# A change to a kernel

A Trainium2 kernel in raw Bass. Each change is traced through the code before it is run; then its result is given, and at the end why.

## The inputs

From the reference program:

~~~python
D_MODEL = 1024
BATCH = 1
SEQ = 256
DEPTH = 1
CHUNK = 64
RNN_WIDTH = 1024
RNN_BLOCKS = 16
RNN_BLOCK_DIM = RNN_WIDTH // RNN_BLOCKS
CONV_WIDTH = 4
LRU_C = 8.0
FOX_HEADS = 16
FOX_HEAD_DIM = 64
FOX_WIDTH = FOX_HEADS * FOX_HEAD_DIM
QUERY_BLOCK = 128
N_BRANCHES = 2
IN_COLS = 2 * RNN_WIDTH + 3 * FOX_WIDTH + FOX_HEADS + N_BRANCHES * D_MODEL
N_EXPERTS = 32
TOP_K = 4
D_FF = 1024
SWIGLU_LIMIT = 7.0
SWIGLU_ALPHA = 1.702
RMS_EPS = 1e-6
kernel_name = "hybrid_rglru_fox_moe_block"
_drawn_inputs = setup_inputs
def setup_inputs(seed: int = 0) -> dict:
    key = jax.random.key(seed)
    ks = jax.random.split(key, 24)
    f32 = jnp.float32
    nrm = lambda k, shape, scale: jax.random.normal(k, shape, f32) * scale
    u = jax.random.uniform(ks[9], (RNN_WIDTH,), f32, 0.9, 0.999)
    sig_l = u ** (1.0 / LRU_C)
    lru_lambda = jnp.log(sig_l) - jnp.log1p(-sig_l)
    return {
        "x": nrm(ks[0], (BATCH, SEQ, D_MODEL), 1.0),
        "g_mix": 1.0 + nrm(ks[1], (D_MODEL,), 0.02),
        "w_in": nrm(ks[2], (D_MODEL, IN_COLS), D_MODEL ** -0.5),
        "conv_w": nrm(ks[3], (CONV_WIDTH, RNN_WIDTH), CONV_WIDTH ** -0.5),
        "conv_b": nrm(ks[4], (RNN_WIDTH,), 0.01),
        "w_rg": nrm(ks[5], (RNN_BLOCKS, RNN_BLOCK_DIM, RNN_BLOCK_DIM), RNN_BLOCK_DIM ** -0.5),
        "b_rg": nrm(ks[6], (RNN_WIDTH,), 0.01),
        "w_ig": nrm(ks[7], (RNN_BLOCKS, RNN_BLOCK_DIM, RNN_BLOCK_DIM), RNN_BLOCK_DIM ** -0.5),
        "b_ig": nrm(ks[8], (RNN_WIDTH,), 0.01),
        "lru_lambda": lru_lambda,
        "b_f": 2.0 + nrm(ks[10], (FOX_HEADS,), 0.1),
        "w_lru_out": nrm(ks[11], (RNN_WIDTH, D_MODEL), RNN_WIDTH ** -0.5),
        "w_fox_out": nrm(ks[12], (FOX_WIDTH, D_MODEL), FOX_WIDTH ** -0.5),
        "w_o": nrm(ks[13], (D_MODEL, D_MODEL), D_MODEL ** -0.5),
        "g_ffn": 1.0 + nrm(ks[14], (D_MODEL,), 0.02),
        "w_router": nrm(ks[15], (D_MODEL, N_EXPERTS), D_MODEL ** -0.5),
        "b_router": nrm(ks[16], (N_EXPERTS,), 0.01),
        "w_gate_up": nrm(ks[17], (N_EXPERTS, D_MODEL, 2 * D_FF), D_MODEL ** -0.5),
        "b_gate_up": nrm(ks[18], (N_EXPERTS, 2 * D_FF), 0.01),
        "w_down": nrm(ks[19], (N_EXPERTS, D_FF, D_MODEL), D_FF ** -0.5),
        "b_down": nrm(ks[20], (N_EXPERTS, D_MODEL), 0.01),
        "g_final": 1.0 + nrm(ks[21], (D_MODEL,), 0.02),
    }
def setup_inputs(seed=0):
    import zlib
    import numpy as np
    out = dict(_drawn_inputs(seed))
    spreads = {}
    factors = {'b_rg': 26.616, 'b_ig': 25.74, 'b_gate_up': 8.0, 'b_down': 8.0, 'g_final': 20.972}
    for name, (base, spread) in spreads.items():
        noise = np.random.default_rng([zlib.crc32(name.encode()), seed]).standard_normal(out[name].shape)
        drawn = base * np.exp(spread * noise) if base else spread * noise
        out[name] = __import__('jax').numpy.asarray(drawn.astype(out[name].dtype))
    for name, factor in factors.items():
        out[name] = (out[name] * factor).astype(out[name].dtype)
    return out
~~~

## The kernel

This version passes the check below. Parts that the changes do not touch are left out, as marked.

~~~python
import math
from contextlib import ExitStack
import numpy as np
import concourse.bass as bass
from concourse import mybir
F32 = mybir.dt.float32
F32R = mybir.dt.float32r
I32 = mybir.dt.int32
ALU = mybir.AluOpType
ACT = mybir.ActivationFunctionType
AX = mybir.AxisListType
P = 128
S, D = 256, 1024
TT = S // P
KT = D // P
HEADS, HD = 16, 64
N_EXP, TOP_K, FF = 32, 4, 1024
CONV = 4
RMS_EPS = 1e-6
LRU_C = 8.0
LIMIT, ALPHA = 7.0, 1.702
MASKED = -1e30
BIG = 3.0e38
CC = 256
CHUNK = 2048
MIX_RING = 5
SLOTS = 64
ROUNDS = S // SLOTS
PAIRS = N_EXP // 2
GU_CHUNKS, DN_CHUNKS = KT, KT // 2
EXP_CHUNKS = GU_CHUNKS + DN_CHUNKS
ALL_CHUNKS = N_EXP * EXP_CHUNKS
C_LRU, C_K, C_Q, C_V, C_LG, C_GL, C_GF, C_WL, C_WF, C_WO = (4 * i for i in range(10))
MIX_CHUNKS = 40
W_IN_COL = {C_LRU: 0, C_K: 3072, C_Q: 2048, C_V: 4096, C_LG: 1024, C_GL: 5136, C_GF: 6160}
F_COL = 5120
assert MIX_CHUNKS % MIX_RING == 0
def together(e0):
    return [(e, c) for lo, hi in ((0, GU_CHUNKS), (GU_CHUNKS, EXP_CHUNKS)) for e in (e0, e0 + 1) for c in range(lo, hi)]
ORDER = together(0) + [(e, c) for e in range(2, N_EXP - 2) for c in range(EXP_CHUNKS)] + together(N_EXP - 2)
PLACE = {ec: q for q, ec in enumerate(ORDER)}
SCRATCH = 1024
N_PLACES = 24
PAIR_AT = [0, 2, 4, 6, 8, 10, 20, 22, 12, 14, 16, 18]
# ... lines 45 to 52 stand in the diff
    for turn, h in enumerate(range(N_PLACES + SINGLES, QUAD_FROM, 2)):
        loads.append((h, 2, PAIR_AT[(turn + SINGLES // 2) % len(PAIR_AT)]))
    for turn, h in enumerate(range(QUAD_FROM, ALL_CHUNKS, 4)):
        p = QUAD_AT[turn % len(QUAD_AT)]
        if h < QUAD_TO:
            loads.append((h, 4, p))
        elif h < ALL_CHUNKS - 2 * DN_CHUNKS:
            loads += [(h, 2, p), (h + 2, 2, p + 2)]
# ... lines 61 to 81 stand in the diff
                 w_lru_out, w_fox_out, w_o, g_ffn, w_router, b_router, w_gate_up, b_gate_up,
                 w_down, b_down, g_final, out):
    ctx = ExitStack()
    with ctx:
        def sb(name, shape, dt=F32):
            return ctx.enter_context(nc.sbuf_tensor(name, shape, dt))
        def bank(name):
            return ctx.enter_context(nc.psum_tensor(name, [P, 512], F32))
        def sem(name):
            return ctx.enter_context(nc.semaphore(name))
        def alias(name, shape, dt, at):
            return nc.alloc_sbuf_tensor_at(name, shape, dt, offset=at)
        BUF = 4 * CHUNK
        PADDED = 4 * KT * (S + CONV - 1)
        slab_bytes = 26 * BUF + PADDED
        sb("slab", [P, slab_bytes // 4])
        where = [nc.sbuf_base - slab_bytes]
        def take(n=BUF):
            at = where[0]
            where[0] += n
            return at
        def room(name, n):
            sb(name, [P, n // 4])
            return nc.sbuf_base - n
        in_order = ["spare", "spare2", "spare3", "spare4", "spare5", "spare6", "spare7", "lg", "k", "v", "q", "att", "xc", "mix2",
                    "mix3", "whi0", "r", "i", "whi1", "mix4", "mix0", "hl", "mix1", "lp"]
        place_at = [take(PADDED if n == "lp" else BUF) for n in in_order]
        at = dict(zip(in_order, place_at))
        mix_at = [at[f"mix{i}"] for i in range(MIX_RING)]
        mix = [alias(f"mix{i}", [P, CHUNK], F32, at) for i, at in enumerate(mix_at)]
        whi_at = [at[f"whi{i}"] for i in range(2)]
        w_hi = [alias(f"w_hi{i}", [P, KT, CC], F32R, at) for i, at in enumerate(whi_at)]
        w_lo = [alias(f"w_lo{i}", [P, KT, CC], F32R, at) for i, at in enumerate(mix_at)]
        k_at, lg_at, q_at, v_at, hl_at, xc_at, lp_at = (at[n] for n in ("k", "lg", "q", "v", "hl", "xc", "lp"))
        hh_at, x_at = take(), take()
        x_sb = alias("x_sb", [P, TT, D], F32, x_at)
        hT_hi = alias("hT_hi", [P, KT, S], F32R, hh_at)
# ... lines 119 to 123 left out
        I = alias("I", [P, KT, S], F32, i_at)
# ... lines 125 to 137 left out
        bias = [alias(f"bias{i}", [P, 3 * P], F32, b) for i, b in enumerate((bias_at, probs_at + 2 * 4 * 2 * 3 * P))]
# ... lines 139 to 170 left out
        assert [place_at[p] for p in FIRST] == [at[n] for n in (
# ... lines 172 to 174 left out
        slot = [alias(f"slot{i}", [P, CHUNK], F32, p) for i, p in enumerate(place_at)]
        pairs = {i: alias(f"pair{i}", [P, 2 * CHUNK], F32, place_at[i]) for i in sorted({p for _, n, p in LOADS if n == 2})}
        quads = {i: alias(f"quad{i}", [P, 4 * CHUNK], F32, place_at[i]) for i in QUAD_AT}
        spill = 8
        yo = slot[YO_PLACE].rearrange("p (t d) -> p t d", t=TT)
        h2T_mid, h2T_tail = (alias(n, [P, 2, S], F32, gl_at + 4 * 512 * i) for i, n in enumerate(("h2T_mid", "h2T_tail")))
# ... lines 181 to 186 left out
        gfin_b = slot[GFIN_PLACE][:, 0:D]
        junk = [slot[GFIN_PLACE][:, D:2 * D], yo[:, 1, :]]
# ... lines 189 to 202 left out
        route_at = room("route", sum(4 * TT * w for _, w in widths))
        lg, rep, top8, msk, expw = (alias(n, [P, TT, w], F32, route_at + 4 * TT * sum(x for _, x in widths[:i]))
                                    for i, (n, w) in enumerate(widths))
# ... lines 206 to 212 left out
        nothing = stat[:, 68:69]
        pj = [bank("pj0"), bank("pj1")]
        acc_pair = [ctx.enter_context(nc.psum_tensor(n, [P, 1024], F32)) for n in ("s", "pt")]
        ps, (pt, po) = ([both[:, 0:512], both[:, 512:1024]] for both in acc_pair)
        ga, gb = bank("ga"), bank("gb")
        ob = [po, ga]
        gate_banks = [ps, [ga, gb]]
        v_banks = [[pj[0], po], [pj[1], gb]]
        xT_bank = [ps[0], ps[1], pt, po]
        acc = [[ps[0], ps[1]], [pt, po]]
        out_banks = [[pt, po], pj]
        sig_first, sig = ps[0], pj[0]
        quarter_bank = [ga, gb, ps[0], ps[1]]
        pos_at = [bank[:, 256:256 + N_EXP] for bank in (ga, pj[1])]
        mix_loaded = [sem(f"mix{i}_loaded") for i in range(MIX_RING)]
        loaded = [sem(f"slot{i}_loaded") for i in range(N_PLACES)]
        x_loaded = [sem(f"x{t}_loaded") for t in range(TT)]
        rows_loaded, gatew_loaded, small_loaded, late_loaded = (
            sem(n) for n in ("rows_loaded", "gatew_loaded", "small_loaded", "late_loaded"))
# ... lines 232 to 255 left out
        sumsq2, sumsq2_ready, rms2, combT_psum, combT_ready, h2T_psum, h2T_ready, router_psum, neg_top, exp_top, mask_ready, pos_psum = (
            sem(n) for n in ("sumsq2", "sumsq2_ready", "rms2", "combT_psum", "combT_ready", "h2T_psum", "h2T_ready", "router_psum", "neg_top",
# ... lines 258 to 264 left out
        selw_transposed, selwt_ready, act_transposed, actT_ready, y_ready, scattered = (
            sem(n) for n in ("selw_transposed", "selwt_ready", "act_transposed", "actT_ready", "y_ready",
# ... lines 267 to 279 left out
                pair, half = divmod(c - g, 2)
                col = W_IN_COL[g] + pair * 2 * CC
                return w_in[half * D // 2:(half + 1) * D // 2, col:col + 2 * CC].rearrange("(k p) n -> p k n", p=P)
            if g == C_WO:
                half, pair = divmod(c - g, 2)
                return w_o[half * D // 2:(half + 1) * D // 2, pair * 2 * CC:(pair + 1) * 2 * CC].rearrange("(k p) n -> p k n", p=P)
            if g in W_IN_COL:
                w, col = w_in, W_IN_COL[g] + (c - g) * CC
            else:
                w, col = {C_WL: w_lru_out, C_WF: w_fox_out, C_WO: w_o}[g], (c - g) * CC
            return w[:, col:col + CC].rearrange("(k p) n -> p k n", p=P)
        @block.sync
        def _(sp):
            for t in range(TT):
                sp.dma_start(x_sb[:, t, :], x[0, t * P:(t + 1) * P, :]).then_inc(x_loaded[t], 16)
            def load_src(e, c, n):
                if c < GU_CHUNKS:
                    rows, i0 = w_gate_up[bass.ds(e, 1), c // 4 * 4 * P:(c // 4 + 1) * 4 * P, :], c % 4
                else:
                    j, i0 = divmod(c - GU_CHUNKS, 2)
                    rows = w_down[bass.ds(e, 1), 4 * j * P:4 * (j + 1) * P, :]
                return rows.rearrange("e (p i) n -> p (e i n)", i=4)[:, i0 * CHUNK:(i0 + n) * CHUNK]
            free_after = {mix_at[i]: (lambda c=MIX_CHUNKS - MIX_RING + i: sp.wait_ge(chunk_done, c + 1)) for i in range(MIX_RING)}
            for name in ("spare", "spare2", "spare3", "spare4", "spare5", "spare6", "spare7"):
                free_after[at[name]] = lambda: None
            free_after[lg_at] = lambda: sp.wait_ge(ylru_ready, 1)
            free_after[k_at] = lambda: sp.wait_ge(s_psum, HEADS)
            free_after[probs_at] = lambda: sp.wait_ge(o_psum, HEADS)
            free_after[v_at] = lambda: sp.wait_ge(o_psum, HEADS)
            free_after[q_at] = lambda: (sp.wait_ge(o_hi_ready, 2), sp.wait_ge(o_lo_ready, 2))
            free_after[hl_at] = lambda: sp.wait_ge(chunk_done, C_WF + 4)
            free_after[lp_at] = lambda: sp.wait_ge(merged_ready, 5)
            free_after[xc_at] = lambda: (sp.wait_ge(m_hi_ready, 5), sp.wait_ge(m_lo_ready, 5))
            free_after[whi_at[0]] = lambda: sp.wait_ge(chunk_done, MIX_CHUNKS - 1)
            def load_expert(load):
                h, n, p = LOADS[load]
                e, c = ORDER[h]
                if AFTER[load] < 0:
# ... lines 318 to 329 stand in the diff
                sp.dma_start(bias[head % 2][:, :], decay_rows[head:head + 1, :].broadcast_to([P, 3 * P])).then_inc(bias_loaded[head % 2], 16)
            for c in range(MIX_CHUNKS):
                if c == 4:
                    sp.wait_ge(preset, 2)
                    sp.dma_start(wf[:, :, 0:HEADS], w_in[:, F_COL:F_COL + HEADS].rearrange("(k p) n -> p k n", p=P)).then_inc(small_loaded, 16)
                    sp.dma_start(bf[:, :], b_f.rearrange("(h a) -> h a", a=1)).then_inc(small_loaded, 16)
                    sp.dma_start(wr[:, :, :].rearrange("p (m i) n -> p m (i n)", i=4),
                                 w_router.rearrange("(m p i) n -> p m (i n)", p=P, i=4)).then_inc(small_loaded, 16)
                    sp.dma_start(brt[:, :], b_router.rearrange("(a n) -> a n", a=1).broadcast_to([P, N_EXP])).then_inc(small_loaded, 16)
                if c in EARLY:
                    load_expert(EARLY[c])
                if c >= MIX_RING:
                    sp.wait_ge(chunk_done, c - MIX_RING + 1)
                if c == 0:
                    for part, landed in enumerate((first_front, mix_loaded[0])):
                        ks = slice(part * KT // 2, (part + 1) * KT // 2)
                        sp.dma_start(mix[0].rearrange("p (k n) -> p k n", k=KT)[:, ks, :], mixer_chunk_src(0)[:, ks, :]).then_inc(landed, 16)
                    continue
                sp.dma_start(mix[c % MIX_RING].rearrange("p (k n) -> p k n", k=KT // 2 if c // 4 * 4 in (C_V, C_WO) else KT),
                             mixer_chunk_src(c)).then_inc(mix_loaded[c % MIX_RING], 16)
                if c == C_V + 3:
                    sp.wait_ge(cum_ready, 1)
                    sp.dma_start(decay_rows[:, 0:P], fz[:, 3, 0:P]).then_inc(decay_stored, 16)
                    sp.dma_start(decay_rows[:, P:], fz[:, 3, :]).then_inc(decay_stored, 16)
                    sp.wait_ge(decay_stored, 32)
                    load_bias(0)
                    load_bias(1)
                elif C_V + 5 <= c < C_V + 3 + HEADS:
                    load_bias(c - (C_V + 3))
                if c == 7:
                    for w, first in ((w_rg, 0), (w_ig, 1)):
                        heads = w.rearrange("(j two) i o -> two i j o", two=2)
                        for h in range(2):
                            o0 = HD * ((first + h) % 2)
                            sp.dma_start(gate_w[HD * h:HD * h + HD, :, o0:o0 + HD], heads[h]).then_inc(gatew_loaded, 16)
            load_expert(len(EARLY))
            sp.wait_ge(logits_ready, HEADS)
            for q in range(4):
                sp.dma_start(bgu[q * N_EXP:(q + 1) * N_EXP, :], b_gate_up[:, q * 512:(q + 1) * 512]).then_inc(late_loaded, 16)
            def load_halves(load, part):
                h, _, p = LOADS[load]
                cols = slice(part * CHUNK // 2, (part + 1) * CHUNK // 2)
                sp.dma_start(pairs[p][:, :].rearrange("p (c x) -> p c x", c=2)[:, :, cols],
                             load_src(*ORDER[h], 2).rearrange("p (c x) -> p c x", c=2)[:, :, cols]).then_inc(loaded[p], 16)
            for load in range(len(EARLY) + 1, BY_HALVES[0]):
                if place_at[LOADS[load][2]] == at["mix2"]:
                    sp.wait_ge(chunk_done, C_WO + 2)
                    load_halves(BY_HALVES[0], 0)
                load_expert(load)
            sp.wait_ge(half_chunk, 3)
            load_halves(BY_HALVES[2], 0)
            sp.wait_ge(chunk_done, MIX_CHUNKS)
            load_halves(BY_HALVES[0], 1)
            load_halves(BY_HALVES[2], 1)
            for load in range(BY_HALVES[-1] + 1, len(LOADS) - 1):
                if load == BDN_LOAD:
                    sp.wait_ge(selw_ready, 1)
                    for g in range(4):
                        sp.dma_start(bdn[g * N_EXP:(g + 1) * N_EXP, :], b_down[:, g * CC:(g + 1) * CC]).then_inc(late_loaded, 16)
                load_expert(load)
            h, _, p = LOADS[-1]
            sp.wait_ge(chunk_done, MIX_CHUNKS + AFTER[-1] + 1)
            for part, landed in enumerate((loaded[p], end_loaded)):
                cols = slice(part * CHUNK // 2, (part + 1) * CHUNK // 2)
                sp.dma_start(slot[p][:, cols], load_src(*ORDER[h], 1)[:, cols]).then_inc(landed, 16)
# ... lines 395 to 398 left out
            with sp.If(over > 0):
                sp.wait_ge(chunk_done, MIX_CHUNKS + ALL_CHUNKS)
                with sp.Fori(1, ROUNDS) as r:
                    with sp.Fori(0, N_EXP) as e:
                        for c in range(EXP_CHUNKS):
                            sp.wait_ge(chunk_done, r * ALL_CHUNKS + e * EXP_CHUNKS + (MIX_CHUNKS + c - EXP_CHUNKS + 1))
                            sp.dma_start(slot[spill + c][:, :], load_src(e, c, 1)).then_inc(loaded[spill + c], 16)
            sp.end_ifs()
            for n, (t, h) in enumerate(((0, 0), (0, 1), (1, 0))):
# ... lines 408 to 412 left out
        def _(g):
# ... lines 414 to 442 left out
            g.tensor_tensor(w_lo[0][:, KT // 2:, :], mix[0][:, CHUNK // 2:].rearrange("p (k n) -> p k n", k=KT // 2),
# ... lines 444 to 457 left out
        def _(act):
# ... lines 459 to 524 left out
            for part, ready in enumerate((second_hi_front, hi_ready)):
# ... lines 526 to 540 left out
            for c in range(KT):
# ... lines 542 to 555 left out
                for j in (c, c + 1):
                    act.wait_ge(gates_psum, j + 1)
                    for gates, b_at, first in ((R, V_BRG, 0), (I, V_BIG, 1)):
                        for h in range(2):
                            o0, rows_h = HD * ((first + h) % 2), slice(HD * h, HD * h + HD)
# ... lines 561 to 564 left out
            for s in range(HEADS + 2):
# ... lines 566 to 574 left out
                if s < HEADS:
                    act.wait_ge(logits_ready, s + 1)
                    for q, (lo, hi) in enumerate(((0, P), (P, 3 * P))):
# ... lines 578 to 659 left out
            def sigmoid_of(n, to=sig):
                act.wait_ge(gate_ready, n + 1)
                act.activation(to[:, :], gate, ACT.Sigmoid, scale=ALPHA).then_inc(sig_ready, 1)
            def actT_copy(n, to=actT, src=pj[0]):
                act.wait_ge(act_transposed, n + 1)
                act.activation(to, src[:, :].rearrange("p (j h s) -> p j h s", h=2, s=SLOTS), ACT.Identity).then_inc(actT_ready, 1)
            def selWT_copy(p, src=pj[1]):
                act.wait_ge(selw_transposed, p + 1)
                act.activation(selWT, src[:, :].rearrange("p (i n) -> p i n", i=2), ACT.Identity).then_inc(selwt_ready, 1)
            def Y_copy(n, chunks=None):
                act.wait_ge(chunk_done, n * EXP_CHUNKS + (MIX_CHUNKS + EXP_CHUNKS) if chunks is None else chunks)
# ... lines 671 to 690 left out
            for n in range(2, N_EXP - 1):
# ... lines 692 to 702 left out
                if n == COMB_AT:
                    act.wait_ge(combT_psum, 1)
                    act.activation(combT, pj[1][:, 0:S], ACT.Identity).then_inc(combT_ready, 1)
# ... lines 706 to 713 left out
            with act.If(over > 0):
                with act.Fori(1, ROUNDS) as r:
                    with act.Fori(0, PAIRS) as p:
# ... lines 717 to 727 left out
            act.end_ifs()
# ... lines 729 to 747 left out
        def _(dve):
# ... lines 749 to 803 left out
            def taps(c, first, last):
                dve.wait_ge(tap_ready, 2 * c + 2)
                for i in range(first, last + 1):
# ... lines 807 to 875 left out
            for s in range(HEADS + 2):
                if 1 <= s <= HEADS:
# ... lines 878 to 880 left out
                    for q, (lo, hi) in enumerate(((0, P), (P, 3 * P))):
# ... lines 882 to 888 left out
                if s < HEADS:
                    dve.wait_ge(bias_masked, s + 1)
                    dve.wait_ge(s_psum, s + 1)
                    link(v.tensor_tensor(L[:, s % 2, :], ps[s % 2][:, 0:3 * P], bias[s % 2][:, :], ALU.add))
# ... lines 893 to 960 left out
            def build_onehot(p):
                v.tensor_copy(onehot[:, :, :].rearrange("p (i h) s -> p i h s", i=2),
                              half_pick[:, bass.ds(p * 2, 2), :].unsqueeze(3).broadcast_to([P, 2, 2, SLOTS])).then_inc(onehot_ready, 1)
# ... lines 964 to 967 left out
            def add_residual(pair, t):
                return v.tensor_tensor(strips(pair, t).rearrange("q i n -> q n i"),
                                       x_sb[:, t, pair * 512:(pair + 1) * 512].rearrange("q (n i) -> q n i", i=4),
                                       out_banks[pair][t][:, :].rearrange("q (n i) -> q n i", i=4), ALU.add)
            dve.wait_ge(chunk_done, C_WO + 3)
            for t in range(TT):
                add_residual(0, t).then_inc(dve_evac, 1)
            def add_last(t):
                add_residual(1, t).then_inc(x2_last, 1)
# ... lines 977 to 1039 left out
            def build_sel_at(p, marks):
                v.tensor_tensor(sel, iota[:, :, :].unsqueeze(1).broadcast_to([P, TT, 2, SLOTS]),
                                pos[:, :, bass.ds(p * 2, 2)].unsqueeze(3).broadcast_to([P, TT, 2, SLOTS]),
# ... lines 1043 to 1046 left out
            def weigh_sel_at(p, marks):
                wide = [P, 2, 2, SLOTS]
                halves = [selW[:, t, :, :].rearrange("p i (u s) -> p i u s", u=2) for t in range(TT)]
                for t in range(TT):
                    v.tensor_tensor(halves[t], iota[:, :, :].unsqueeze(1).broadcast_to(wide),
                                    pos[:, t, bass.ds(p * 2, 2)].unsqueeze(2).unsqueeze(3).broadcast_to(wide),
                                    ALU.is_equal).then_inc(marked, 1)
                dve.wait_ge(marked, marks + 3)
                for t in range(TT):
                    ins = v.tensor_tensor(halves[t], halves[t],
                                          comb[:, t, bass.ds(p * 2, 2)].unsqueeze(2).unsqueeze(3).broadcast_to(wide), ALU.mult)
# ... lines 1058 to 1063 left out
            def glu_of(n, chunks=None, sig=sig):
                dve.wait_ge(chunk_done, n * EXP_CHUNKS + (MIX_CHUNKS + GU_CHUNKS) if chunks is None else chunks)
# ... lines 1066 to 1095 left out
            for n in range(N_EXP):
# ... lines 1097 to 1101 left out
                if n % 2 and p < PAIRS:
# ... lines 1103 to 1107 left out
                    dve.wait_ge(chunk_done, n * EXP_CHUNKS + (MIX_CHUNKS + GU_CHUNKS + 1))
# ... lines 1109 to 1114 left out
            with dve.If(over > 0):
                with dve.Fori(1, ROUNDS) as r:
# ... lines 1117 to 1119 left out
                    with dve.Fori(0, PAIRS) as p:
# ... lines 1121 to 1123 left out
                        dve.wait_ge(chunk_done, n * EXP_CHUNKS + MIX_CHUNKS)
# ... lines 1125 to 1131 left out
            dve.end_ifs()
# ... lines 1133 to 1156 left out
        def _(pe):
            mm = nc.tensor.matmul
            pe.wait_ge(ident_ready, 1)
            def stay_awake(count, to=pj[1]):
                for _ in range(count):
                    mm(to[:, 0:P], ident[:, :], ident[:, :], start=True, stop=True)
            stay_awake(8)
            pe.wait_ge(norm_loaded, 16)
            nc.tensor.transpose(gb[:, 0:KT], rows[V_GMIX:V_GMIX + KT, :], ident[0:KT, 0:KT]).then_inc(vec_psum, 1)
            stay_awake(8)
# ... lines 1167 to 1186 left out
            def v_chunk(c):
# ... lines 1188 to 1196 left out
                for t in range(TT):
                    for m in range(KT // 2):
# ... lines 1199 to 1201 left out
                        for n, (w, x_) in enumerate(((w_hi[b], hT_hi), (w_hi[b], hT_lo), (w_lo[r], hT_hi))):
# ... lines 1203 to 1206 left out
            def chunk(c):
# ... lines 1208 to 1213 left out
                for a, k in [(a, k) for a in range(2) for k in range(KT)]:
                    if a == 0 and k == KT // 2:
                        pe.wait_ge(lo_back_ready, c)
                    for n, (w, x_) in enumerate(((w_hi[b], a_hi), (w_hi[b], a_lo), (w_lo[r], a_hi))):
                        to = gb[:, 0:S] if c == C_WF + 3 and a else pj[b][:, a * S:(a + 1) * S]
                        last = mm(to, w[:, k, a * P:(a + 1) * P], x_[:, k, :], start=(k == 0 and n == 0), stop=(k == KT - 1 and n == 2))
# ... lines 1220 to 1222 left out
            def out_slice(c, t, m):
                half, pair = divmod(c - C_WO, 2)
                k, b, r = half * KT // 2 + m, c % 2, c % MIX_RING
                for n, (w, x_) in enumerate(((w_hi[b], y_hi), (w_hi[b], y_lo), (w_lo[r], y_hi))):
# ... lines 1227 to 1247 left out
            def first_chunk():
                front, rear = range(0, KT // 2), range(KT // 2, KT)
                def product(w, x_, k, first=False, end=False):
                    for a in range(2):
                        last = mm((pj[0], gb)[a][:, 0:S], w[0][:, k, a * P:(a + 1) * P], x_[:, k, :], start=first, stop=end)
# ... lines 1253 to 1256 left out
                for k in front:
                    if k % 2 == 0:
                        if k:
                            stay_awake(1, pj[1])
                        pe.wait_ge(hT_hi_ready, k // 2 + 1)
                    product(w_hi, hT_hi, k, first=(k == 0))
# ... lines 1263 to 1314 left out
            for s in range(HEADS + 2):
                if s < HEADS and s % 2 == 0:
# ... lines 1317 to 1323 left out
                    for q, (c0, n) in enumerate(((0, P), (P, 2 * P))):
                        for h in range(2):
                            r0 = HD * h
                            last = mm(ps[h][:, c0:c0 + n], Q[r0:r0 + HD, j, q * P:(q + 1) * P], K[r0:r0 + HD, j, 0:n],
# ... lines 1328 to 1369 left out
                        last = nc.tensor.transpose(acc[c // 2][c % 2][:, j * S + t * P:j * S + (t + 1) * P],
                                                   x2[:, t, (2 * c + j) * P:(2 * c + j + 1) * P], ident[:, :])
                last.then_inc(h2T_psum, 1)
            def route(c, t):
                for k in (2 * c, 2 * c + 1):
                    last = mm((ga, gb)[t][:, 0:N_EXP], h2T_at(k)[:, t * P:(t + 1) * P], wr[:, k, :], start=(k == 0),
                              stop=(k == KT - 1))
                return last
            def last_chunk():
                pe.wait_ge(hi_ready, MIX_CHUNKS - 1)
                pe.wait_ge(lo_front_ready, MIX_CHUNKS)
                for t in range(TT):
                    for m in range(KT // 2):
                        if t == 0 and m == KT // 4:
                            pe.wait_ge(lo_back_ready, MIX_CHUNKS - 1)
                        if t == 1 and m == 0:
                            x2_transpose(0)
                            x2_transpose(1)
                        if t == 1 and m == 1:
                            x2_transpose(2, (0,))
                            x2_transpose(3, (0,))
                        if t == 1 and m == KT // 2 - 1:
                            pe.wait_ge(h2T_ready, 2)
                            route(0, 0)
                            route(1, 0)
                            pe.wait_ge(h2T_ready, 3)
                            route(2, 0)
                            pe.wait_ge(h2T_last, 1)
                            route(3, 0).then_inc(router_psum, 1)
                        last = out_slice(MIX_CHUNKS - 1, t, m)
                        if m == (KT // 2 - 1, KT // 4 - 1)[t]:
                            last.then_inc(half_chunk, 1)
                last.then_inc(chunk_done, 1)
            for c in range(3):
                out_chunk(C_WO + c)
            pe.wait_ge(wr_ready, 1)
            pe.wait_ge(ri_ready, 4 * KT)
# ... lines 1407 to 1412 stand in the diff
            pe.wait_ge(mask_ready, 1)
            mm(pos_at[0], tri, msk[:, 0, :], start=True, stop=True).then_inc(pos_psum, 1)
            mm(pos_at[1], ones, msk[:, 0, :], start=True, stop=False)
            pe.wait_ge(h2T_ready, 4)
            route(2, 1)
            pe.wait_ge(h2T_last, 2)
            route(3, 1).then_inc(router_psum, 1)
            def transpose_max():
                pe.wait_ge(maxp_ready, 1)
                nc.tensor.transpose(po[0:1, 0:P], stat[:, 36:37], ident[:, :]).then_inc(maxT_psum, 1)
            def add_residual(t, h):
                mm(acc[t][h][:, :], ident[:, :], as_read(x2)[:, t, h, :, :].rearrange("q i n -> q n i"), start=False, stop=True,
                   skip_group_check=True)
            def gather_half(b):
                for k in range(b * KT // 2, (b + 1) * KT // 2):
                    for t in range(TT):
                        last = mm((ga, gb)[b][:, k % 4 * P:(k % 4 + 1) * P], x2[:, t, k * P:(k + 1) * P], sel[:, t, :, :],
                                  start=(t == 0), stop=(t == TT - 1))
                last.then_inc(gathered, 1)
            def gate_up_bias(i, start=True):
                for b in range(2):
                    half = slice(b * 2 * N_EXP, (b + 1) * 2 * N_EXP)
                    mm(pj[b][:, :], onehot[half, 2 * i:2 * i + 2, :].rearrange("p h s -> p (h s)"), bgu[half, :], start=start,
                       stop=False, skip_group_check=not start)
            def gate_up(i, chunk_at, first=False, rear=None, between=None):
                if not first:
                    gate_up_bias(i)
                for c in range(GU_CHUNKS):
                    w = chunk_at(c)
                    if between:
                        between(c)
                    if first and c == 3:
                        gather_tile(2, 1)
                        gather_tile(3, 1)
                    if first and c % 4 < 2:
                        pe.wait_ge(first_by_act, c // 2 + c % 2 + 1)
                    elif first and c % 2 == 0:
                        pe.wait_ge(first_by_dve, c // 4 + 1)
                    if first and c == 2:
                        pe.wait_ge(late_loaded, 64)
# ... lines 1453 to 1456 left out
                    for q in range(4):
                        h = SLOTS * (q % 2)
                        last = mm(pj[q // 2][h:h + SLOTS, :], hg[:, c, i, :], w[:, q * 512:(q + 1) * 512],
                                  start=(first and c == 0), stop=(c == GU_CHUNKS - 1), skip_group_check=first)
                    last.then_inc(chunk_done, 1)
            def transpose_selW(to=pj[1]):
                for i in range(2):
                    for t in range(TT):
                        last = nc.tensor.transpose(to[:, (i * TT + t) * P:(i * TT + t + 1) * P], selW[:, t, i, :], ident[:, :])
                last.then_inc(selw_transposed, 1)
            def transpose_act(to=pj[0]):
                for j in range(4):
                    last = nc.tensor.transpose(to[:, j * P:(j + 1) * P],
                                               up.rearrange("p (r i) -> p i r", i=4)[:, j, :], ident[:, :])
                last.then_inc(act_transposed, 1)
            def transpose_comb():
                for t in range(TT):
                    for g in range(4):
                        last = mm(pj[1][g * N_EXP:(g + 1) * N_EXP, t * P:(t + 1) * P], comb[:, t, :], ident[:, :], start=True, stop=True)
                last.then_inc(combT_psum, 1)
            def add_down_bias():
                for step in range(2):
                    for t, g in ((0, step), (0, step + 2), (1, 1 - step), (1, 3 - step)):
                        rows_g = slice(g * N_EXP, (g + 1) * N_EXP)
                        mm(acc[t][g // 2][:, g % 2 * CC:(g % 2 + 1) * CC], combT[rows_g, t * P:(t + 1) * P], bdn[rows_g, :],
                           start=False, stop=True, skip_group_check=True).then_inc(combT_psum, 1)
                    pe.wait_ge(combT_psum, 5 + 4 * step)
            def down(i, chunk_at, actT=actT, to=gb, which=range(DN_CHUNKS), second_half=None):
                for c in which:
                    w = chunk_at(GU_CHUNKS + c)
                    for a in range(2):
                        f = 2 * c + a
                        if second_half and f == KT - 1:
                            second_half()
                        for q in range(2):
                            h = SLOTS * q
                            last = mm(to[h:h + SLOTS, :], actT[:, f % 4, f // 4, :],
                                      w[:, a * D + q * 512:a * D + (q + 1) * 512], start=(f == 0), stop=(f == KT - 1))
                    last.then_inc(chunk_done, 1)
            def scatter(i, t, first=False, Y=Y, signal=None):
                for q in range(2):
                    h = SLOTS * q
                    last = mm(acc[t][q][:, :], selWT[h:h + SLOTS, i, t * P:(t + 1) * P], Y[h:h + SLOTS, :],
                              start=first, stop=True, skip_group_check=True)
# ... lines 1501 to 1519 left out
            def chunk_of(n, c):
                h = PLACE[n, c]
                load = LOAD_OF[h]
                if h == LOADS[load][0] and load not in BY_HALVES[1::2]:
                    pe.wait_ge(loaded[PLACE_OF[h]], 16 * COUNT[load])
                first, n_halves, p = LOADS[load]
                if load in BY_HALVES:
                    side = (load - BY_HALVES[0]) % 2
                    return pairs[p - side][:, bass.ts(side, CHUNK)]
                return {1: slot, 2: pairs, 4: quads}[n_halves][p][:, bass.ts(h - first, CHUNK)]
# ... lines 1530 to 1537 left out
            gate_up(0, lambda c: chunk_of(0, c), first=True)
# ... lines 1539 to 1542 left out
            pe.wait_ge(up_ready, 1)
            gate_up(1, lambda c: chunk_of(1, c), between=early_transposes)
            pe.wait_ge(actT_ready, 1)
            down(0, lambda c: chunk_of(0, c), actT_first)
            pe.wait_ge(act_ready, 2)
            transpose_act()
            pe.wait_ge(y_ready, 1)
            gather_half(1)
            pe.wait_ge(selwt_ready, 1)
            for t in range(TT):
                scatter(0, t, True)
            pe.wait_ge(actT_ready, 2)
            pe.wait_ge(hgb_ready, 1)
            down(1, lambda c: chunk_of(1, c))
            def up_to_act(p, i, n, chunk_at, last=False):
                if i == 0:
                    pe.wait_ge(hga_ready, p)
                    pe.wait_ge(onehot_ready, p + 1)
                else:
                    pe.wait_ge(selwt_ready, p + 1)
                gate_up(i, chunk_at, rear=p if i == 0 else None)
                if not last:
                    if i == 0:
                        pe.wait_ge(sel_ready, p + 2)
                    else:
                        pe.wait_ge(y_ready, n)
                    gather_half(i)
                if i == 0:
                    pe.wait_ge(selw_ready, p + 1)
                    pe.wait_ge(up_ready, n + 1)
                    transpose_selW(ga if last else pj[1])
                pe.wait_ge(y_ready, n)
                scatter(1 - i, 0)
                pe.wait_ge(act_ready, n + 1)
                transpose_act(gb if last else pj[0])
                scatter(1 - i, 1)
            def before_down(p, i, n):
                pe.wait_ge(actT_ready, n + 1)
# ... lines 1581 to 1620 stand in the diff
            pe.wait_ge(selwt_ready, PAIRS)
            down(0, lambda c: chunk_of(N_EXP - 2, c), actT_late, which=range(0, 2))
            pe.wait_ge(act_ready, N_EXP)
            transpose_act()
            down(0, lambda c: chunk_of(N_EXP - 2, c), actT_late, which=range(2, 4))
            pe.wait_ge(actT_ready, N_EXP)
            down(1, lambda c: chunk_of(N_EXP - 1, c), to=ga, which=range(0, 1))
            pe.wait_ge(y_ready, N_EXP - 1)
            scatter(0, 0)
            down(1, lambda c: chunk_of(N_EXP - 1, c), to=ga, which=range(1, DN_CHUNKS), second_half=lambda: pe.wait_ge(end_loaded, 16))
            scatter(0, 1)
            over = pe.value_load(flag_i[0:1, 0:1], min_val=0, max_val=1)
            pe.wait_ge(y_ready, N_EXP)
            for t in range(TT):
                scatter(1, t, Y=Y_last, signal=bank_done)
            with pe.If(over > 0):
                with pe.Fori(1, ROUNDS) as r:
                    with pe.Fori(0, PAIRS) as p:
                        pair = r * PAIRS + p
                        pe.wait_ge(sel_ready, pair + 1)
                        gather_half(0)
                        gather_half(1)
                        pe.wait_ge(hga_ready, pair)
                        pe.wait_ge(hgb_ready, pair)
                        pe.wait_ge(onehot_ready, pair + 1)
                        for i in range(2):
                            n = r * N_EXP + p * 2 + i
                            def chunk_at(c):
                                pe.wait_ge(loaded[spill + c], n * 16 + 16 * (TOTAL[spill + c] - N_EXP + 1))
                                return slot[spill + c][:, :]
                            gate_up(i, chunk_at)
                            pe.wait_ge(act_ready, n + 1)
                            if i == 0:
                                pe.wait_ge(selw_ready, pair + 1)
                                transpose_selW()
                            transpose_act()
                            pe.wait_ge(actT_ready, n + 1)
                            pe.wait_ge(selwt_ready, pair + 1)
                            down(i, chunk_at)
# ... lines 1660 to 1662 left out
            pe.end_ifs()
_INS = ["x", "g_mix", "w_in", "conv_w", "conv_b", "w_rg", "b_rg", "w_ig", "b_ig", "lru_lambda", "b_f", "w_lru_out",
        "w_fox_out", "w_o", "g_ffn", "w_router", "b_router", "w_gate_up", "b_gate_up", "w_down", "b_down", "g_final"]
def kernel(**inputs):
# ... lines 1667 to 1670 left out
    for name in _INS:
        a = np.ascontiguousarray(inputs[name])
        arrays[f"in_{name}"] = a
        args.append(nc.dram_tensor(f"in_{name}", a.shape, mybir.dt.from_np(a.dtype), kind="ExternalInput").ap())
# ... lines 1675 to 1678 left out
~~~

## The check

Each version is built for the chip and then run in the instruction-level simulator with its race detector on. The run must end, and the outputs must be finite and agree with the reference within bounds. A version can fail by a data race, a semaphore race, a deadlock, NaN or inf, wrong values, a read of memory that it has not written, or a refusal by the build. The simulator fills memory that was never written with NaN and refuses most reads of bytes that still belong to an earlier tile.

## Change 1, to the kernel above

~~~diff
--- before.py
+++ after.py
@@ -45,8 +45,7 @@
 SINGLES = 12
 QUAD_AT = [0, 4, 8, 20, 12, 16]
 FIRST = [p + i for p in PAIR_AT for i in range(2)]
-COMB_AT = 8
-RESIDUAL_AT = 6
+COMB_AT = 14
 QUAD_FROM, QUAD_TO = EXP_CHUNKS * 8, EXP_CHUNKS * (N_EXP - 4)
 def plan():
     loads = [(h, 1, FIRST[h % N_PLACES]) for h in range(N_PLACES + SINGLES)]
@@ -61,21 +60,26 @@
         else:
             loads += [(h + m, 1, p + m) for m in range(4)]
     return loads
-LOOPED = range(QUAD_FROM // (2 * EXP_CHUNKS) + 1, QUAD_TO // (2 * EXP_CHUNKS))
+LOOPED = range(1, 14)
+IN_TURNS = range(2 * EXP_CHUNKS * LOOPED[0], 2 * EXP_CHUNKS * (LOOPED[-1] + 1))
 LOADS = plan()
 BY_HALVES = range(N_PLACES - 4, N_PLACES)
-AFTER, COUNT, LOAD_OF, PLACE_OF, TOTAL = [], [], {}, {}, [0] * N_PLACES
+AFTER, COUNT, SIGNAL, LOAD_OF, PLACE_OF, TOTAL = [], [], [], {}, {}, [0] * N_PLACES
 _last = {}
 for _i, (_h, _n, _p) in enumerate(LOADS):
     AFTER.append(max((_last.get(_p + _m, -1) for _m in range(_n))))
-    TOTAL[_p] += 1 if _i not in BY_HALVES else 2 * (_i in BY_HALVES[::2])
-    COUNT.append(TOTAL[_p])
+    if _h in IN_TURNS:
+        SIGNAL.append((QUAD_AT[(_h - IN_TURNS[0]) // 4 % len(QUAD_AT)], _n))
+    else:
+        SIGNAL.append((_p, 1 if _i not in BY_HALVES else 2 * (_i in BY_HALVES[::2])))
+    TOTAL[SIGNAL[-1][0]] += SIGNAL[-1][1]
+    COUNT.append(TOTAL[SIGNAL[-1][0]])
     for _m in range(_n):
         _last[_p + _m] = _h + _m
         LOAD_OF[_h + _m], PLACE_OF[_h + _m] = _i, _p + _m
 EARLY = {12: 0, 14: 1, 16: 2, 18: 3, 20: 4, 22: 5, 24: 6, 29: 7, 33: 8, 36: 9, 37: 10, 38: 11}
 GFIN_PLACE, YO_PLACE = 0, 4
-BDN_LOAD = next(i for i, (h, _, _) in enumerate(LOADS) if h >= 6 * EXP_CHUNKS)
+BDN_LOAD = next(i for i, (h, _, _) in enumerate(LOADS) if h >= 11 * EXP_CHUNKS)
 NVEC = 72
 V_GMIX, V_CONVW, V_CONVB, V_BRG, V_BIG, V_LAM, V_GFFN = 0, 8, 40, 48, 56, 64, 72
 def hybrid_block(nc, x, g_mix, w_in, conv_w, conv_b, w_rg, b_rg, w_ig, b_ig, lru_lambda, b_f,
@@ -318,12 +322,16 @@
                     free_after[place_at[p]]()
                 else:
                     sp.wait_ge(chunk_done, MIX_CHUNKS + AFTER[load] + 1)
-                to = {1: slot, 2: pairs, 4: quads}[n][p]
+                s, units = SIGNAL[load]
+                if h in IN_TURNS:
+                    to = quads[p - h % 4][:, h % 4 * CHUNK:(h % 4 + n) * CHUNK]
+                else:
+                    to = {1: slot, 2: pairs, 4: quads}[n][p][:, :]
                 if n < 4 or c < GU_CHUNKS:
-                    sp.dma_start(to[:, :], load_src(e, c, n)).then_inc(loaded[p], 16)
+                    sp.dma_start(to, load_src(e, c, n)).then_inc(loaded[s], 16 * units)
                 else:
-                    sp.dma_start(to[:, :].rearrange("p (m x) -> p m x", m=2),
-                                 w_down[bass.ds(e, 1), :, :].rearrange("e (m p i) n -> p (e m) (i n)", m=2, p=P)).then_inc(loaded[p], 16)
+                    sp.dma_start(to.rearrange("p (m x) -> p m x", m=2),
+                                 w_down[bass.ds(e, 1), :, :].rearrange("e (m p i) n -> p (e m) (i n)", m=2, p=P)).then_inc(loaded[s], 16 * units)
             def load_bias(head):
                 if head >= 2:
                     sp.wait_ge(logits_ready, head - 1)
@@ -1407,6 +1415,7 @@
             last_chunk()
             route(0, 1)
             route(1, 1)
+            stay_awake(2, ps[0])
             x2_transpose(2, (1,))
             x2_transpose(3, (1,))
             pe.wait_ge(prefix_ready, 2)
@@ -1581,40 +1590,42 @@
                 if i == 1:
                     pe.wait_ge(hgb_ready, p + 1)
             def chunk_in_turn(p, i, c):
-                h = 2 * EXP_CHUNKS * LOOPED[0] + i * EXP_CHUNKS + c
-                load = LOAD_OF[h]
-                for turn, at_p in enumerate(LOOPED):
-                    there = LOAD_OF[h + 2 * EXP_CHUNKS * turn]
-                    assert LOADS[there][1:] == LOADS[load][1:] and COUNT[there] == COUNT[load] + turn
-                    assert PLACE[2 * at_p + i, c] == h + 2 * EXP_CHUNKS * turn
-                first, n_halves, place = LOADS[load]
-                if h == first:
-                    pe.wait_ge(loaded[place], p * 16 + 16 * (COUNT[load] - LOOPED[0]))
-                return {2: pairs, 4: quads}[n_halves][place][:, bass.ts(h - first, CHUNK)]
-            for n in [*range(2, 2 * LOOPED[0]), *range(2 * LOOPED[-1] + 2, N_EXP - 2)]:
+                h = IN_TURNS[0] + i * EXP_CHUNKS + c
+                place = QUAD_AT[h // 4 % len(QUAD_AT)]
+                last = h // 4 * 4 + 3
+                units = COUNT[LOAD_OF[last]]
+                for at_p in LOOPED:
+                    turn = 2 * EXP_CHUNKS * (at_p - LOOPED[0])
+                    assert PLACE[2 * at_p + i, c] == h + turn and PLACE_OF[h + turn] == place + h % 4
+                    assert SIGNAL[LOAD_OF[last + turn]][0] == place and COUNT[LOAD_OF[last + turn]] == units + 4 * (at_p - LOOPED[0])
+                if h % 4 == 0:
+                    pe.wait_ge(loaded[place], p * 64 + 16 * (units - 4 * LOOPED[0]))
+                return quads[place][:, bass.ts(h % 4, CHUNK)]
+            with pe.Fori(LOOPED[0], LOOPED[-1] + 1) as turn:
+                for one in range(2):
+                    def chunk_at(c):
+                        return chunk_in_turn(turn, one, c)
+                    up_to_act(turn, one, turn * 2 + one, chunk_at)
+                    before_down(turn, one, turn * 2 + one)
+                    if one == 0:
+                        with pe.If(turn == COMB_AT // 2):
+                            pe.wait_ge(selwt_ready, COMB_AT // 2 + 1)
+                            transpose_comb()
+                            pe.wait_ge(late_loaded, 128)
+                            pe.wait_ge(combT_ready, 1)
+                            add_down_bias()
+                            for t in range(TT):
+                                for h in range(2):
+                                    add_residual(t, h)
+                        pe.end_ifs()
+                    down(one, chunk_at)
+            for n in range(2 * LOOPED[-1] + 2, N_EXP - 2):
                 p, i = divmod(n, 2)
-                if n == 2 * LOOPED[-1] + 2:
-                    with pe.Fori(LOOPED[0], LOOPED[-1] + 1) as turn:
-                        for one in range(2):
-                            def chunk_at(c):
-                                return chunk_in_turn(turn, one, c)
-                            up_to_act(turn, one, turn * 2 + one, chunk_at)
-                            before_down(turn, one, turn * 2 + one)
-                            down(one, chunk_at)
                 def chunk_at(c):
                     return chunk_of(n, c)
                 up_to_act(p, i, n, chunk_at)
                 before_down(p, i, n)
-                if n == COMB_AT:
-                    pe.wait_ge(selwt_ready, p + 1)
-                    transpose_comb()
                 down(i, chunk_at)
-                if n == COMB_AT:
-                    pe.wait_ge(late_loaded, 128)
-                    pe.wait_ge(combT_ready, 1)
-                    add_down_bias()
-                if RESIDUAL_AT <= n < RESIDUAL_AT + 2 * TT:
-                    add_residual((n - RESIDUAL_AT) // 2, n % 2)
             up_to_act(PAIRS - 1, 0, N_EXP - 2, lambda c: chunk_of(N_EXP - 2, c), last=True)
             gate_up(1, lambda c: chunk_of(N_EXP - 1, c))
             pe.wait_ge(actT_ready, N_EXP - 1)
~~~

### Trace

1. Hunks in diff order.
   - Constants: `COMB_AT` 8→14, and `RESIDUAL_AT` goes.
   - Plan: `LOOPED` becomes 1..13, with new `IN_TURNS` and `SIGNAL`. `TOTAL`/`COUNT` now count units on a signalling semaphore. `BDN_LOAD` moves from h≥72 to h≥132.
   - `load_expert`: the destination is a slice of `quads`, and the increment is `16 * units` on `loaded[s]`.
   - `stay_awake(2, ps[0])` is added after `route(1, 1)`.
   - TensorE loop: `chunk_in_turn` waits once per four chunks. The loop covers pairs 1..13. An `If` inside it does the comb transpose, down bias and residual.

2. Plan by hand. `EXP_CHUNKS`=12, so `IN_TURNS` = range(24, 336). `FIRST` is 0..11, 20..23, 12..19. Singles h=24..35 take places 0..11. Pairs start at h=36 with `PAIR_AT[6]`=20, then 22, 12, 14, 16, 18, and h=48 is back at 0. Quads start at h=96 with `QUAD_AT[0]`=0. Every h in range therefore sits at `QUAD_AT[(h-24)//4 % 6] + h % 4`. For example, h=38 gives 20+2=22, which matches. `p - h % 4` is always a key of `quads`.

3. Order of experts: `together(0)` fills 0..23 and expert 2 starts at h=24. Expert 27 ends at h=335, so the assertion `PLACE[2 * at_p + i, c] == h + turn` holds for turns 1..13. `h // 4 % 6` at h=24 is 0 and at h=36 is 3 (place 20), as loaded.

4. Do the counts match the waits? Base 0: h=0 leaves 1 unit, and h=24..27 make it 5. The wait at pair 1 is 64 + 16*(5-4) = 80 = 16*5. Turn 2 (pairs 48 and 50, two units each) reaches 9, and the wait is 128+16 = 144. Turn 4 (quad 96) reaches 17, and the wait is 256+16 = 272. Turn 13 reaches 53, and the wait is 832+16 = 848. Base 16 starts at 2, because halves load 20 counts 2 and load 21 counts 0. Loads 44 and 46 bring it to 6, and the wait is 64+32 = 96. All are exact.

5. Can a wait be met by the wrong increments? Up to four DMAs share `loaded[0]` in turn 1. The Trainium skill warns that intermediate values say nothing when DMAs share a semaphore, and that an increment above 16 gets its excess from the sequencer. Each wait asks for the full sum of everything issued so far, so none of the four can be missing.
   A later turn's increment could only fill the count if it were issued before the wait passed. Load h=48 waits `chunk_done` for AFTER=25, which comes after TensorE's wait at h=24. Load h=24 waits for chunk 0, after the h=0 wait. Load 25, which now signals `loaded[0]`, waits for chunk 1, later still. Closed by `sp.wait_ge(chunk_done, MIX_CHUNKS + AFTER[load] + 1)`.

6. After the loop: loads 336 (place 0) and 338 (place 2). `loaded[2]` held 1 unit from h=2, so the count for 338 is 2 and `chunk_of` waits 32. `loaded[0]` goes from 53 to 54. Both derive from the same `TOTAL`. In overflow n=32 waits 16*32 + 16*(TOTAL-31) = 16*(TOTAL+1), one new load. Consistent.

7. Could the coarser wait deadlock? TensorE at h=24 needs loads 24..27, which need chunks 0..3. At h=44 it needs loads 44 and 46, needing chunks 20..23. SP issues in order of h, and each load needs a chunk about 24 earlier, so no cycle forms. BDN at h=132 needs only `selw_ready` 1, and the preceding load (h=128) needs chunk 107. Its four DMAs take `late_loaded` from 64 to 128, consumed at expert 14 (h=168). Load 132 is not gated on expert 14. No cycle.

8. Operand shapes. A single's `to` is [128, 2048] and a pair's [128, 4096], matching `load_src(e, c, n)`. A quad with c=8 still rearranges an [128, 8192] AP with m=2. Increments 32 and 64 are multiples of 16, which the Trainium skill describes as handled. TensorE reads `quads[place]` with `bass.ts(h % 4, CHUNK)`: the same bytes as the DMA wrote, through the same alias.

9. `stay_awake(2, ps[0])` writes `ps[0][:, 0:128]`. The previous contents are from `x2_transpose(0)`, into `acc[0][0]` = `ps[0]`. Has its reader finished? `last_chunk` waits `h2T_ready` 2 before `route(0, 0)` and `route(1, 0)`, which read the copies of c=0 and 1. `route(0, 1)` reads token tile 1 of the same copies with no further wait, so the copies are whole by then. The next x2 transposes go to `acc[1]`. `pos_at` lies in `ga` and `pj[1]`. The next writers of `ps[0]` visible here are TensorE gathers with their own start, `sig_first` after gate 0, and scatter with `first=True`. No concurrent access shows.

10. The `If` at turn 7, expert 14. `before_down` has waited `actT_ready` 15 and the block waits `selwt_ready` 8, so `pj[1]` is evacuated as it was at the old even n=8. `transpose_comb` increments `combT_psum` to 1. `add_down_bias` makes it 5, then 9, meeting its waits. Outside the block nothing depends on these totals in printed lines except ScalarE's wait for 1.

11. New order: `combT_ready` is now awaited before `down(0)`, where formerly it came after. Can ScalarE reach its `combT` copy before down 14 finishes? At `n == COMB_AT` it waits only `combT_psum` 1, but lines 692 to 702 precede it. If they held a `Y_copy(14)`, which waits `chunk_done` 14*12+52, a cycle would follow. Those lines are left out. The printed facts demand only sigmoid, selWT and actT copies before that point, and lines 706 to 713 offer room for Y after it. Not shown to fail.

12. Accumulation. The bias and residual use `start=False` on `acc`, already started by `scatter(0, t, True)`. No `start=True` matmul touches those banks in the loop, since scatter's default is `first=False`. The residual reads `x2`, which `gather_half` still reads to the end and in overflow, so the later time is safe. The four `add_residual(t, h)` calls cover the same four banks once each, as n=6..9 did.

13. Lifetimes moved later: `comb` is still read by `weigh_sel_at` in overflow. `bdn` and `combT` placements are left out. `RESIDUAL_AT` has no remaining printed use. The condition `turn == COMB_AT // 2` compares a loop value, where the printed passing code compares only `over > 0`. Its support cannot be read here.

14. Loop start at pair 1: `up_to_act` waits `hga_ready` 1, `onehot_ready` 2 and `y_ready` n=2, the same expressions the peeled calls used. The remaining experts 28 and 29 follow through `range(2 * LOOPED[-1] + 2, N_EXP - 2)`.

15. Weighing. The riskiest new access is four DMAs on one semaphore feeding one wait. It closes by the full-sum wait plus the `AFTER` wait. The residual risks are the unseen ScalarE order before `combT` (a hang) and the equality condition inside a loop (a refusal). No printed line gives a fault, so the forecast is a pass.

Verdict before the run: it passes the check (chance of passing: 77 in 100).

### Result

The version passed the check. It also gave the right result on a Trainium2 chip.

## Why change 1 passed

A near version failed with a data race:

~~~text
PsumBankConflict: PSUM bank conflict (core 0): Activation READ(pj1) and the earlier PE WRITE(pj1) both use PSUM bank 1, partitions 0-31, and nothing orders them: the earlier instruction is PE instruction #2965 and engine Activation is only synchronized with PE instructions through #2960.
Prior Instruction I-5546 :  PE Matmult out=[dt.float32@pj1_set+128:[[512, 32], [1, 128]]] in=[dt.float32@ident_set:[[128, 128], [1, 128]], dt.float32@GL_74_set+1952:[[2048, 128], [1, 32]]] start_tensor_calc=True stop_tensor_calc=True tile_size=(128, 32) tile_position=(0, 0) 
[cut]
~~~

From that version to this one:

~~~diff
--- before.py
+++ after.py
@@ -1610,4 +1610,5 @@
                     if one == 0:
                         with pe.If(turn == COMB_AT // 2):
+                            pe.wait_ge(selwt_ready, COMB_AT // 2 + 1)
                             transpose_comb()
                             pe.wait_ge(late_loaded, 128)
~~~

The place it could most easily have broken is bank `pj[1]` at turn 7. `transpose_selW` puts pair 7's transposed weights there, ScalarE's `selWT_copy` reads them, and the moved `transpose_comb` overwrites them. In `up_to_act` the `selwt_ready` wait exists only for `i == 1`, but the block runs for `one == 0`. `before_down` waits `actT_ready` 15, which belongs to the copy of `pj[0]`.

`pe.wait_ge(selwt_ready, COMB_AT // 2 + 1)` waits for 8. `selWT_copy` adds one per pair, so 8 means the copy for pair 7 has finished reading.

The near version lacks exactly that line. Its message gives a PE write of 32 partitions at `pj1_set+128` with `ident_set` as an operand and `tile_size=(128, 32)`: this fits `transpose_comb` at `t = 1, g = 0`. The Activation reader is likely `selWT_copy`; the message does not name its instruction. Before the change, `pe.wait_ge(selwt_ready, p + 1)` under `n == COMB_AT` gave the same protection.

The deciding rule, in the message and the Trainium skill's PSUM page, is that two engines on one bank and quadrant must be ordered. That page measures wrong reads and an error on trn2; the near version on a chip: not run.

The regrouped weight loads hold because each wait asks for the full sum, for example 16*53 = 848 at turn 13, and because the `AFTER` wait keeps the next turn's loads on that semaphore from being issued before the wait has passed.

The trace in hindsight. Step 10 decided it: it named the block's wait for `selwt_ready` 8 as what empties `pj[1]`. The recounted sums hold: 80, 144, 272 and 848 at base 0, 96 at base 16, 32 for load 338, `combT_psum` 1, 5, 9. Step 15 ranked the shared load semaphores as riskiest, while the near run broke at step 10's place. Step 9 rested on left-out copies behind `h2T_ready`, step 11 on left-out ScalarE lines, step 13 on left-out placements and unseen support for the equality condition. The pass settles for this version the possible `combT_ready` cycle and whether that condition builds.

To carry over. When a block that reuses a PSUM bank is moved into another loop or branch, check that the wait on the other engine's read of that same bank moves with it, since a wait on a neighbouring bank's copy does not by itself cover it.
